# Hybrid attention step: modulated norm, projections, rope, softmax, gates and output projection

A Trainium2 kernel in Tile, and a series of changes to it. Each change is traced through the code, then its result is given.

The kernel normalises and modulates the tokens, projects them to queries, keys, values and gates, and runs 36 attention units followed by the output projection. Most fp32 operands are split into a high and a low F32R part, and the tensor engine adds their products in PSUM. `later(n, f)` queues a function n steps ahead in `agenda`, and `tick` runs the functions of the current step, so the order of the code follows from these delays. In a unit, `scores` makes or transposes the exponentials of a block, `values` accumulates them against the values in a bank of tag `C`, and `inverse`, `gated` and `parts` finish the unit. Tile inserts the semaphores and gives each tile a slot of its tag, such as the two slots of `sgl` or the single slot of `iv`.

## The inputs

The reference program's inputs, by name, type and shape:

~~~text
x_prompt: float32 [1, 128, 1024]
x_sample: float32 [1, 1024, 1024]
cache_k_a: float32 [1, 1, 128, 2, 64]
cache_v_a: float32 [1, 1, 128, 2, 64]
cache_k_b: float32 [1, 1, 128, 2, 64]
cache_v_b: float32 [1, 1, 128, 2, 64]
c: float32 [1, 1024]
c_ctx: float32 [1024]
w_mod: float32 [1, 1024, 3072]
b_mod: float32 [1, 3072]
norm_gain: float32 [1, 1024]
w_in: float32 [1, 1024, 2560]
qn_a: float32 [1, 64]
kn_a: float32 [1, 64]
qn_b: float32 [1, 64]
kn_b: float32 [1, 64]
sink_b: float32 [1, 8]
w_out: float32 [1, 1024, 1024]
~~~

## The kernel

This version passes the check below. Parts that the changes do not touch are left out, as marked.

~~~python
from contextlib import ExitStack
import numpy as np
import concourse.bass as bass
import concourse.tile as tile
from concourse import mybir
from concourse._compat import with_exitstack
F32 = mybir.dt.float32
F32R = mybir.dt.float32r
BF16 = mybir.dt.bfloat16
AF = mybir.ActivationFunctionType
ALU = mybir.AluOpType
AX = mybir.AxisListType
PSUM = bass.MemoryType.PSUM
DRAM = bass.MemoryType.DRAM
P = 128
D = 1024
KT = D // P
HD = 64
NT = 9
TOK = NT * P
NL = 8
GRID_W = 64
THETA = 10000.0
EPS = 1e-6
NEG = -1e30
CQ = {0: 0, 1: 1280}
CG = {0: 768, 1: 2048}
CKV = {0: 512, 1: 1792}
WRAW = 3
PROMPT_AT = 32
KS = (0, 1, 4, 5, 2, 3, 6, 7)
PL_DVE = (1, 2, 3)
SUMS_AT = 3
LAG = 3
LEAD = 4
EARLY = (0, 2)
LOADED = 4
NAT_AT = (0, 1, 2, 3)
NAT_FIRST = (0, 1, 2, 3)
MX_AT = (-4, -3, -2, -2, -1, 4, 5, 5, 7, 7, 8, 8)
MX_FIRST = (0, 1, 2, 2, 3, 4, 4, 5, 6, 6, 7, 8)
PH_DVE = 0
MX_END = 10
SPLIT_LAG = 2
WO_LATE = {12: 8, 13: 9, 11: 21, 14: 22, 15: 23}
WO_STEPS = ((0, 4, 4), (1, 5, 5), (2, 6), (3, 7), (4, 8, 6), (5, 9), (6, 11), (7, 12, 10), (8, 13), (9, 14), (10, 16))
TURN = 2
PUT_LOW = 2
QUERY_AT = (0, 2, 3, 6)
PAD = 2
SECOND_FROM = 5
WARM = (8, 4)
LOADLEAD = 5
OUTRATE = 2.5
PADRATE = 3
ADDED = (4, 9)
POOL_LO = ("gb",)
NOG = 5
PES = 3
GATE_LATE = 2
END_AT = (1, 4, 6, 9)
PROMPT_END = (2, 4, 5, 7)
QTS = 5
PROMPT_LEAD = 4
EX_AT = (2, 2, 5)
ROWS_AT = (1, 1, 4, 6)
KV_ORDER = [0] + list(range(1, NT))
GATE_AT = (3, 7)
QUERY_LAST = (0, 1, 2, 4)
CACHE_AT = 8
VC_AT = 6
ONES_AT = 14
KEY_AT = (1, 3, 4)
KEY_TURN = 3
KEYS = 3
AHEAD = 3
THIRDS = [(0, 512), (512, 768), (768, TOK)]
GROUP = (1, 2, 4)
def place(t):
    return (t - 1) % NT
def in_order(tc, engines=None):
    last = {}
    for ins in tc.nc.cur_bb.bb.instructions:
        e = ins.engine
        if engines is not None and e not in engines:
            continue
        if e in last:
            tc.add_manual_dep(ins, last[e].name,
                              mybir.DependencyInfo(mybir.DependencyClass.NoSync, mybir.DependencyReason.DATA),
                              reason="in_order")
        last[e] = ins
@with_exitstack
def hybrid_step(ctx, tc, x_prompt, x_sample, cache_k_a, cache_v_a, cache_k_b, cache_v_b,
# ... lines 94 to 100 left out
    dram = ctx.enter_context(tc.tile_pool(name="dram", bufs=1, space=DRAM))
    q_dram = [[dram.tile([P, 1024], F32, name=f"qd{t}_{m}") for m in range(2)] for t in range(NT)]
    g_dram = dram.tile([16 * HD, TOK], F32, name="gd")
    gate_row = dram.tile([2, D], F32, name="gate_row")
    r_dram = [dram.tile([4, P], F32, name=f"rd{i}") for i in range(2 * NL)]
    agenda = {}
    now = [0]
    def later(n, f):
        agenda.setdefault(now[0] + n, []).append(f)
    def tick():
        now[0] += 1
        for f in agenda.pop(now[0], ()):
            f()
    ps = ctx.enter_context(tc.tile_pool(name="ps", bufs=1, space=PSUM))
    BANKS = {"A": 2, "B": 2, "C": 2, "D": 1, "E": 1}
    turn = {"mm": 0, "tr": 0}
    mm_tags = ["BAAB"]
    def bank(tag, name):
        return ps.tile([P, 512], F32, tag=tag, name=name, bufs=BANKS[tag])
    def bank_mm(name):
        turn["mm"] += 1
        return bank(mm_tags[0][turn["mm"] % len(mm_tags[0])], name)
    def bank_tr(name):
        turn["tr"] += 1
        return bank("DE"[turn["tr"] % 2], name)
    cst = ctx.enter_context(tc.tile_pool(name="cst", bufs=1))
    ident_r = cst.tile([P, P], F32R, name="ident_r")
    ident_b = cst.tile([P, P], BF16, name="ident_b")
    few = ctx.enter_context(tc.tile_pool(name="few", bufs=1, side="right"))
    sink = few.tile([P, 8], F32, name="sink")
    nsink = few.tile([P, 8], F32, name="nsink")
    mhalf = few.tile([P, 8], F32, name="mhalf")
    nc.vector.memset(mhalf, -0.5)
    m_nat = [few.tile([P, 4], F32R, name=f"m_nat{i}") for i in range(2)]
    diag = few.tile([4, 4], F32, name="diag")
    few.tile([P, 8], F32, name="pad0")
    def rsqrt_mean(pool, ss, n, width, name):
        ms = pool.tile([P, width], F32, tag="ms", name=f"ms_{name}")
        nc.vector.tensor_scalar(ms, ss, 1.0 / n, EPS, op0=ALU.mult, op1=ALU.add)
        r = pool.tile([P, width], F32, tag="rs", name=f"rs_{name}")
        nc.gpsimd.tensor_tensor(r, ms, mhalf[:, :width], op=ALU.pow)
        return r
    p1 = ExitStack()
    hp = ctx.enter_context(tc.tile_pool(name="hT", bufs=1))
    h_tile = {}
    for i, (a, b) in enumerate(THIRDS):
        for lo in range(2):
            for c in range(0, KT, GROUP[i]):
                h_tile[lo, i, c] = hp.tile([P, GROUP[i], b - a], F32R, tag=f"h{lo}{i}{c}", name=f"h{lo}_{i}_{c}")
    def h_at(lo, i, k, to):
        c = k - k % GROUP[i]
        return h_tile[lo, i, c][:, k - c, to]
    def third(ts):
        for i, (a, b) in enumerate(THIRDS):
            if a <= ts.start and ts.stop <= b:
                return i, slice(ts.start - a, ts.stop - a)
    sm = p1.enter_context(tc.tile_pool(name="sm", bufs=1))
    gain4 = sm.tile([P, 4, HD], F32, name="gain4")
    gsw4 = sm.tile([P, 4, HD], F32, name="gsw4")
    a_mod = sm.tile([P, KT, 2], F32, name="a_mod")
    b_col = sm.tile([P, KT, 2], F32, name="b_col")
    silc = sm.tile([P, 16], F32, name="silc")
    sm.tile([P, 16], F32, name="pad1")
    wrp = p1.enter_context(tc.tile_pool(name="wr", bufs=WRAW))
    wp = p1.enter_context(tc.tile_pool(name="w", bufs=8))
    class Weights:
        def __init__(self, cols, tag):
            self.pools = [(wrp, WRAW)] * KT
            self.cols, self.tag, self.hi, self.lo, self.raw = cols, tag, [], [], []
        def load(self):
# ... lines 171 to 174 left out
            raw = pool.tile([P, 512], F32, tag="raw", name=f"raw{self.tag}_{k}", bufs=bufs)
# ... lines 176 to 180 left out
        def load_all(self):
            for _ in range(sum(n for _, n in set(self.pools))):
                self.load()
        def split(self, eng=None):
            k = len(self.hi)
            h = wp.tile([P, 512], F32R, tag="whi", name=f"whi{self.tag}_{k}")
            l = wp.tile([P, 512], F32R, tag="wlo", name=f"wlo{self.tag}_{k}")
            nc.scalar.copy(h, self.raw[k])
            eng = eng or (nc.gpsimd if self.tag in POOL_LO and k % 2 else nc.vector)
            eng.tensor_tensor(l, self.raw[k], h, op=ALU.subtract)
            self.hi.append(h)
            self.lo.append(l)
            self.load()
    W_QA = Weights([(CQ[0], 512)], "qa")
    W_QB = Weights([(CQ[1], 512)], "qb")
    W_GA = Weights([(CG[0], 512)], "ga")
    W_KV = Weights([(CKV[0], 256), (CKV[1], 256)], "kv")
    W_GB = Weights([(CG[1], 512)], "gb")
    def project(out, w, t, k):
        i, tok = third(slice(P * place(t), P * place(t) + P))
        nc.tensor.matmul(out, h_at(0, i, k, tok), w.hi[k], start=(k == 0), stop=False)
        nc.tensor.matmul(out, h_at(0, i, k, tok), w.lo[k], start=False, stop=False)
        nc.tensor.matmul(out, h_at(1, i, k, tok), w.hi[k], start=False, stop=(k == KT - 1))
    def gate_products(out, w, ch, ts, k, first=True, last=True, part=None):
        cs = slice(P * ch, P * ch + P)
        if part != 1:
            gate_high(out, w, cs, ts, k, first)
        if part != 0:
            i, to = third(ts)
            nc.tensor.matmul(out, w.hi[k][:, cs], h_at(1, i, k, to), start=False, stop=(k == KT - 1 and last))
    def gate_high(out, w, cs, ts, k, first):
        i, to = third(ts)
        nc.tensor.matmul(out, w.hi[k][:, cs], h_at(0, i, k, to), start=(k == 0 and first), stop=False)
        nc.tensor.matmul(out, w.lo[k][:, cs], h_at(0, i, k, to), start=False, stop=False)
# ... lines 215 to 229 left out
    sg_tile = []
    def put_gates(pg, m, ch, ts):
        n = ts.stop - ts.start
        sg = sg_tile[-1](f"sg{m}_{ch}_{ts.start}")[:, 0:n]
        nc.scalar.activation(sg, pg, AF.Silu)
        r0 = 512 * m + P * ch
        (nc.scalar, nc.sync)[m].dma_start(g_dram[r0 : r0 + P, ts], sg)
    def put_pair(pg, ch):
        sg = sg_tile[-1](f"sgp{ch}")
        nc.scalar.activation(sg, pg, AF.Silu)
        nc.scalar.dma_start(g_dram[P * ch : P * ch + 2 * P, 512:768].rearrange("(c p) n -> p c n", p=P),
                            sg.rearrange("p (c n) -> p c n", c=2))
    def gates(w, m, nxt, thirds):
        pieces = [(ch, slice(a, b)) for a, b in thirds for ch in range(4)]
        for ch, ts in pieces:
            pg = bank_mm(f"pg{m}_{ch}_{ts.start}")[:, 0 : ts.stop - ts.start]
            block(pg, lambda k: gate_products(pg, w, ch, ts, k), nxt, nxt and (ch, ts) == pieces[-1])
            later(1, lambda pg=pg, ch=ch, ts=ts: put_gates(pg, m, ch, ts))
            yield
    FIRST = [1, 2, 3, 4, 5, 6]
    with tc.tile_pool(name="st", bufs=2, side="right") as st:
        ident = st.tile([P, P], F32, name="ident", bufs=1)
# ... lines 252 to 255 left out
        colt = st.tile([P, 48], F32, name="colt", bufs=1)
        nc.sync.dma_start(colt, cols)
        st.tile([P, 16], F32, name="pad3", bufs=1)
        wm = []
        def load_wm(j):
            w = st.tile([P, KT, 2, P], F32, tag="wm", name=f"wm{j}", bufs=3)
            for ks in (slice(0, 4), slice(4, 8)) if j == 0 else (slice(0, 8),):
                nc.sync.dma_start(w[:, ks], w_mod_ss[j][:, ks])
            wm.append(w)
        nc.scalar.activation(silc, colt[:, 0:16], AF.Silu)
        bsc1 = st.tile([P, 8], F32, name="bsc1", bufs=1)
        st.tile([P, 24], F32, name="pad4", bufs=1)
        nc.vector.tensor_scalar(bsc1, colt[:, 32:40], 1.0, None, op0=ALU.add)
        sil2 = silc.rearrange("p (c k) -> p k c", c=2)
        sil32 = st.tile([P, KT, 32], F32, name="sil32", bufs=1)
# ... lines 271 to 273 left out
        def modulate_rows(j):
            pm = pmod[j] = bank_tr(f"pm{j}")
            for k in range(KT):
                a = 32 * (k % 4)
                nc.tensor.matmul(pm[a : a + 32, 0:256], sil32[:, k, :], wm[j][:, k].rearrange("p s n -> p (s n)"),
                                 start=(k < 4), stop=(k >= 4), tile_position=(0, a))
            mrows[j] = st.tile([P, 256], F32, tag="mrows", name=f"mrows{j}")
            (nc.scalar.copy if j > 1 else nc.vector.tensor_copy)(mrows[j], pm[:, 0:256])
        def modulate(j):
# ... lines 283 to 286 left out
            m4 = st.tile([P, 2, 2], F32, tag="m4", name=f"m4_{j}")
# ... lines 288 to 293 left out
        xT = st.tile([P, KT, TOK], F32, name="xT", bufs=1)
        def load_x(t):
            xn[t] = st.tile([P, D], F32, tag="xn", name=f"xn{t}", bufs=4)
            nc.sync.dma_start(xn[t], x_tile[t])
        def squares(t):
            sq = st.tile([P, D], BF16, tag="sq", name=f"sq{t}", bufs=1)
            ss = st.tile([P, 1], F32, tag="ss", name=f"ss{t}")
            nc.scalar.activation(sq, xn[t], AF.Square, accum_out=ss)
            ms = st.tile([P, 1], F32, tag="ms", name=f"msx{t}")
            nc.gpsimd.tensor_scalar(ms, ss, 1.0 / D, EPS, op0=ALU.mult, op1=ALU.add)
            rx[t] = st.tile([P, 1], F32, tag="rs", name=f"rsx{t}", bufs=4)
            nc.gpsimd.tensor_tensor(rx[t], ms, mhalf[:, 0:1], op=ALU.pow)
        def scaled(t):
            nc.vector.tensor_scalar(xn[t], xn[t], rx.pop(t), None, op0=ALU.mult)
        def turned_tile(t, tags, between=None):
            for c in range(2):
                if c and between:
                    between()
                px[t, c] = bank(tags[c], f"px{t}_{c}")
                for i in range(4):
                    k = 4 * c + i
                    nc.tensor.transpose(px[t, c][:, P * i : P * i + P], xn[t][:, P * k : P * k + P], ident)
        def keep(t, c, copy):
            at = slice(P * place(t), P * place(t) + P)
            copy(xT[:, 4 * c : 4 * c + 4, at], px.pop((t, c)).rearrange("p (k n) -> p k n", n=P))
        def modulated(j, t0, n, cond):
            w = P * n
            dst = slice(P * place(t0), P * place(t0) + w)
            i, to = third(dst)
            a, b = (x[:, j, cond : cond + 1] for x in (a_mod, b_col))
            hf = st.tile([P, 512], F32, tag="hf", name=f"hf{j}_{t0}", bufs=3)
            nc.scalar.activation(h_at(0, i, j, to), xT[:, j, dst], AF.Identity, scale=a, bias=b)
            nc.vector.tensor_scalar(hf[:, :w], xT[:, j, dst], a, b, op0=ALU.mult, op1=ALU.add)
            nc.gpsimd.tensor_tensor(h_at(1, i, j, to), hf[:, :w], h_at(0, i, j, to), op=ALU.subtract)
# ... lines 328 to 339 left out
        def warm(n):
            idle = bank("D", "idle")
            for _ in range(n):
                nc.tensor.matmul(idle, ident_b, ident_b.unsqueeze(1).to_broadcast([P, 4, P]), start=True, stop=True)
        second = [x for k in range(KT) for x in ((k, 7, 2, 0), (k, 0, 1, 1))]
        def first_gates(ch, k, part=None):
            gate_products(big[ch], W_GA, ch, slice(0, 512), k, part=part)
        def next_gates(ch, k):
            o = 256 * (ch % 2)
            gate_products(small[ch // 2][:, o : o + 256], W_GA, ch, slice(512, 768), k, ch % 2 == 0, ch % 2 == 1)
        def more():
            if second:
                modulated(*second.pop(0))
# ... lines 353 to 376 left out
        sg_tile.append(lambda n: st.tile([P, 512], F32, tag="sg", name=n))
        rest = {3: 7, 4: 8, 5: 0}
        for j in range(1, KT + 2):
# ... lines 380 to 433 left out
            if KT - 2 <= j < KT:
                raw = st.tile([P, KT, 2, P], F32, tag="wm", name=f"raw_qa{j}", bufs=3).rearrange(
# ... lines 436 to 460 left out
    def rope_products(pool, qn, nh, tab_c, tab_s, t, name, bufs=2):
        cb = tab_c[:, t - 1, :].unsqueeze(1).to_broadcast([P, nh, HD])
        ra = pool.tile([P, nh, HD], F32, tag="ra", name=f"ra_{name}", bufs=bufs)
        nc.vector.tensor_tensor(ra, qn, cb, op=ALU.mult)
        rb = pool.tile([P, nh, HD], F32, tag="rb", name=f"rb_{name}", bufs=bufs)
        rv = rb.rearrange("p h (b s f) -> p h b s f", s=2, f=16)
        qv = qn.rearrange("p h (b s f) -> p h b s f", s=2, f=16)
        sv = tab_s[:, t - 1, :].rearrange("p (b s f) -> p b s f", s=2, f=16)
        for s in range(2):
            nc.vector.tensor_tensor(rv[:, :, :, s, :], qv[:, :, :, 1 - s, :],
                                    sv[:, :, s, :].unsqueeze(1).to_broadcast([P, nh, 2, 16]), op=ALU.mult)
        return ra, rb
    def rope_tables(pool, which, wait):
        out = []
        for n, src, g in (("tcos", k_cos, gain4), ("tsin", k_sin, gsw4)):
            tab = pool.tile([P, NL, HD], F32, name=f"{n}{which}", bufs=1)
            nc.sync.dma_start(tab, src)
            later(wait, lambda tab=tab, g=g: nc.vector.tensor_tensor(
                tab, tab, g[:, which, :].unsqueeze(1).to_broadcast([P, NL, HD]), op=ALU.mult))
            out.append(tab)
        return out
    with tc.tile_pool(name="qt", bufs=2, side="right") as qt:
        for w in (W_QB, W_KV):
            w.pools = [(qt, KT)] * KT
        sil32 = qt.tile([P, KT, 32], F32, name="sil32g", bufs=1)
        nc.gpsimd.memset(sil32, 0.0)
        nc.vector.tensor_copy(sil32[:, :, 0:2], silc.rearrange("p (c k) -> p k c", c=2))
        wg, bg = [], []
        def gate_sum(n, pg):
            for a in range(0, P, 32):
                nc.vector.tensor_tensor(bg[n], pg[a : a + 2], bg[n], op=ALU.add)
            nc.sync.dma_start(gate_row[:, 512 * n : 512 * n + 512], bg[n])
        def gate_rows(n):
            pg = bank_mm(f"pgate{n}")
            for k in range(KT):
                a = 32 * (k % 4)
                nc.tensor.matmul(pg[a : a + 32], sil32[:, k, :], wg[2 * n + k // 4][:, k % 4, :],
                                 start=(k < 4), stop=(k >= 4), tile_position=(0, a))
            later(1, lambda: gate_sum(n, pg))
        def load_wg(i):
            n, b = divmod(i, 2)
            wg.append(qt.tile([P, 4, 512], F32, tag="wg", name=f"wg{i}"))
            nc.sync.dma_start(wg[i], w_mod_g[512 * b : 512 * b + 512, 512 * n : 512 * n + 512].rearrange(
                "(k p) n -> p k n", p=P))
        def query(pq, m, t, tabs, n=1):
# ... lines 506 to 508 left out
            def squares():
                sq = qt.tile([P, 8, HD], F32, tag="sq", name=f"sq{nm}")
                nc.scalar.activation(sq, pqv, AF.Square)
                ss = qt.tile([P, 8], F32, tag="ss", name=f"ss{nm}")
                nc.vector.tensor_reduce(ss, sq, axis=AX.X, op=ALU.add)
                v["r"] = rsqrt_mean(qt, ss, HD, 8, nm)
            def scale():
                qn = qt.tile([P, 8, HD], F32, tag="qn", name=f"qn{nm}")
                nc.vector.tensor_tensor(qn, pqv, v["r"].unsqueeze(2).to_broadcast([P, 8, HD]), op=ALU.mult)
                v["qn"] = qn
                if t:
                    v["rot"] = rope_products(qt, qn, 8, *tabs[m], t, nm)
            def rotated():
                qf = qt.tile([P, 4, 2, HD], F32, tag="qf", name=f"qf{nm}", bufs=3)
                out = qf.rearrange("p h g d -> p g h d")
                pair = lambda a: a.rearrange("p (g h) d -> p g h d", g=2)
                if t:
                    nc.vector.tensor_tensor(out, *(pair(a) for a in v["rot"]), op=ALU.add)
                else:
                    nc.vector.tensor_tensor(
                        out, pair(v["qn"]), gain4[:, 2 * m, :].unsqueeze(1).unsqueeze(1).to_broadcast([P, 2, 4, HD]),
                        op=ALU.mult)
                v["qf"] = qf
            def turned():
                ptq = bank_tr(f"pt{nm}")
                for h in range(4):
                    nc.tensor.transpose(ptq[:, P * h : P * h + P], v["qf"][:, h].rearrange("p g d -> p (g d)"),
                                        ident_r.bitcast(F32))
                qo = [qt.tile([P, 512], F32R, tag=f"qo{i}", name=f"qo{i}{nm}") for i in range(2)]
                nc.scalar.copy(qo[0], ptq)
                put(qo[0], 0)
                later(1, lambda: low(ptq, qo))
            def low(ptq, qo):
                nc.vector.tensor_tensor(qo[1], ptq, qo[0], op=ALU.subtract)
                later(PUT_LOW, lambda: put(qo[1], 1))
            def put(part, i):
                for g in range(2):
                    nc.scalar.dma_start(q_dram[t][m][64 * i : 64 * i + 64, 512 * g : 512 * g + 512],
                                       part[64 * g : 64 * g + 64].bitcast(F32))
            for d, f in zip(QUERY_LAST if (m, t) == (1, 0) else QUERY_AT, (squares, scale, rotated, turned)):
                later(n + d, f)
        tabs = {0: rope_tables(qt, 0, 2)}
        for m in range(2):
            w, nxt = ((W_QA, W_QB), (W_QB, W_KV))[m]
            ts = list(range(1, NT)) + [0]
            for t in ts:
                pq = bank_mm(f"pq{m}_{t}")
                if m == 1 and t in (ts[GATE_AT[0]], ts[GATE_AT[1]]):
                    gate_rows(len(wg) // 2 - 1)
                if (m, t) in ((0, ts[-2]), (1, ts[GATE_AT[0]])):
# ... lines 559 to 561 left out
                    if n == 0:
                        bgt = qt.tile([34, 512], F32, name="bg", bufs=1)
                    bg.append(bgt[32 * n : 32 * n + 2])
                    nc.sync.dma_start(bg[n], b_mod[:, 2 * D + 512 * n : 2 * D + 512 * n + 512].to_broadcast([2, 512]))
                if t == ts[-2]:
                    nxt.load_all()
                    if m == 0:
                        tabs[1] = rope_tables(qt, 2, 2)
                block(pq, lambda k: project(pq, w, t, k), nxt, t == ts[-1])
                query(pq, m, t, tabs)
        kc = gsw4
        vc = wrp.tile([P, 512], F32, tag="raw", name="vc")[:, 0:256].rearrange("p (m g d) -> p m g d", m=2, g=2)
        for m, (ck, cv) in enumerate(((cache_k_a, cache_v_a), (cache_k_b, cache_v_b))):
            nc.sync.dma_start(kc[:, 2 * m : 2 * m + 2, :], ck[0, 0])
            nc.sync.dma_start(vc[:, m], cv[0, 0])
        pks = []
        for t in KV_ORDER[:AHEAD]:
            pk = bank_mm(f"pk{t}")
            block(pk, lambda k: project(pk, W_KV, t, k), None, False)
            pks.append(pk)
        while agenda:
            tick()
    kv = ctx.enter_context(tc.tile_pool(name="kv", bufs=1, side="right"))
    kha = kv.tile([P, 2, 9, P], F32R, name="kha")
    kla = kv.tile([68, 2, 9, P], F32R, name="kla")
    khb = kv.tile([P, 2, 12, P], F32R, name="khb")
    klb = kv.tile([P, 2, 12, P], F32R, name="klb")
    khp = kv.tile([P, 4, P], F32R, name="khp")
    klp = kv.tile([P, 4, P], F32R, name="klp")
    v_hi = kv.tile([P, 2, 20, 2, HD], F32R, name="v_hi")
    ones_v = kv.tile([P, HD], F32R, name="ones_v")
    POS = [0, 2, 3, 5, 6, 8, 9, 11]
    def window(t):
        return (0 if t == 1 else POS[t - 2]), (12 if t == NL else POS[t] + 1)
    def split_values(src, j):
        nc.vector.tensor_tensor(v_hi[:, :, j : j + 2, 1, :], src, v_hi[:, :, j : j + 2, 0, :], op=ALU.subtract)
    with tc.tile_pool(name="kt", bufs=2) as kt:
        W_GB.pools[WRAW : WRAW + 2] = [(kt, 2)] * 2
        sg_tile.append(lambda n: kt.tile([P, 512], F32, tag="kh", name=n, bufs=KEYS))
        later(4, lambda: nc.gpsimd.tensor_scalar(ones_v, gain4[:, 0, :], 0.0, 1.0, op0=ALU.mult, op1=ALU.add))
        ones = ident_r.bitcast(F32)[64:68].unsqueeze(1)
        for out, n in ((kla[64:68].rearrange("p g b n -> p (g b) n"), 18), (klp[64:68, 0:2], 2)):
            later(ONES_AT, lambda out=out, n=n: nc.vector.tensor_scalar(
                out, ones.to_broadcast([4, n, P]), 0.0, 1.0, op0=ALU.mult, op1=ALU.add))
        tabs = []
        for n, src in (("kcos", k_cos), ("ksin", k_sin)):
            tabs.append(kt.tile([P, NL, HD], F32, name=n, bufs=1))
            nc.sync.dma_start(tabs[-1], src)
        def two(a):
            return a.unsqueeze(2).to_broadcast([P, 4, 2, HD])
        def put_keys(k2, blk, idx, nm, n):
            def turned():
                pt = bank_tr(f"pt{nm}")
                for i in range(4):
                    nc.tensor.transpose(pt[:, P * i : P * i + P], k2[:, i].rearrange("p a d -> p (a d)"),
                                        ident_r.bitcast(F32))
                p4 = pt.rearrange("p (i n) -> p i n", n=P)
                if blk < 0:
                    nc.scalar.copy(khp, p4)
                    low = [(klp[0:64, 0:2], p4[0:64, 0:2], khp[0:64, 0:2]), (klp[:, 2:4], p4[:, 2:4], khp[:, 2:4])]
                else:
                    nc.scalar.copy(kha[:, :, blk, :], p4[:, 0:2])
                    low = [(kla[0:64, :, blk, :], p4[0:64, 0:2], kha[0:64, :, blk, :])]
                    if blk == 0:
                        for g in range(2):
                            four = p4[:, 2 + g].unsqueeze(1).to_broadcast([P, 4, P])
                            nc.scalar.copy(khb[:, g, 1::3, :], four)
                            low.append((klb[:, g, 1::3, :], four, khb[:, g, 1::3, :]))
                    else:
                        at = POS[blk - 1]
                        nc.scalar.copy(khb[:, :, at, :], p4[:, 2:4])
                        low.append((klb[:, :, at, :], p4[:, 2:4], khb[:, :, at, :]))
                later(1, lambda: [nc.vector.tensor_tensor(*a, op=ALU.subtract) for a in low])
            later(n + KEY_TURN, turned)
        def put_values(src, t):
            j = 2 * t if t else 18
            nc.scalar.copy(v_hi[:, :, j : j + 2, 0, :], src)
            later(1, lambda: split_values(src, j))
        def key(pk, t, idx):
# ... lines 641 to 643 left out
            def squares():
                sq = kt.tile([P, 2, 2, HD], F32, tag="sq", name=f"sq{nm}", bufs=1)
                nc.scalar.activation(sq, pkv[:, :, 0], AF.Square)
                ss = kt.tile([P, 4], F32, tag="ss", name=f"ss{nm}")
# ... lines 648 to 650 left out
                if t == 0:
                    vn = kt.tile([P, 4, HD], F32, name="vn", bufs=1).rearrange("p (m g) d -> p m g d", m=2)
# ... lines 653 to 655 left out
            def scale():
                kn = kt.tile([P, 4, HD], F32, tag="kn", name=f"kn{nm}", bufs=1)
                for m in range(2):
                    for g in range(2):
                        i = 2 * m + g
                        nc.vector.scalar_tensor_tensor(kn[:, i], pkv[:, m, 0, g], v["r"][:, i : i + 1],
                                                       gain4[:, 2 * m + 1, :], op0=ALU.mult, op1=ALU.mult)
                v["kn"] = kn
                if t:
                    v["rot"] = rope_products(kt, kn, 4, *tabs, t, nm, 1)
            def final():
                k2 = kt.tile([P, 4, 2, HD], F32, tag="kh", name=f"k2{nm}", bufs=KEYS)
# ... lines 668 to 677 left out
        def tick_now():
            for f in agenda.pop(now[0], ()):
                f()
        def cached():
            k2 = kt.tile([P, 4, 2, HD], F32, tag="kh", name="k2c", bufs=KEYS)
            nc.scalar.copy(k2, two(kc))
            put_keys(k2, 0, 0, "c", 0)
            tick_now()
# ... lines 686 to 699 left out
        later(1, lambda: sg_tile.append(lambda n: wrp.tile([P, 512], F32, tag="raw", name=n)))
# ... lines 701 to 703 left out
    qs = ctx.enter_context(tc.tile_pool(name="qs", bufs=2, side="right"))
    qs.tile([P, 8], F32, name="pad2", bufs=1)
    qp = ctx.enter_context(tc.tile_pool(name="qp", bufs=2, side="right"))
    units = [(t, m, g) for t in range(1, NT) for g in range(2) for m in range(2)]
    units[PROMPT_AT:PROMPT_AT] = [(0, m, g) for g in range(2) for m in range(2)]
    NU = len(units)
# ... lines 710 to 712 left out
    def u_load(i):
        t, m, g = units[i]
        more = i % QTS > 3
        qt_ = (qp2[0] if more else qp).tile([P, 512], F32R, tag="qt", name=f"qt{i}", bufs=QTS - 4 if more else 4)
        nc.sync.dma_start(qt_.bitcast(F32), q_dram[t][m][:, 512 * g : 512 * g + 512])
        qtile[i] = qt_
    def max_items(i):
        t, m, g = units[i]
        out = []
        def item(h, b):
            if h == 0 and b == 0:
                mxtile[i] = qs.tile([P, 4, 3], F32, tag="mx", name=f"mx{i}", bufs=3)
# ... lines 725 to 735 left out
        def finish():
            qb_ = qp.tile([68, 512], F32R, tag="qb", name=f"qb{i}", bufs=2)
# ... lines 738 to 741 left out
            if t > 0:
                m4 = qs.tile([P, 4], F32, tag="m4", name=f"m4{i}", bufs=3)
# ... lines 744 to 748 left out
        def transpose():
            pt = bank("A", f"ptm{i}")
            nc.tensor.transpose(pt[0:4, 0:P].bitcast(F32R), m_nat[i // 2 % 2], ident_r)
            nc.vector.tensor_tensor(qbtile[i][64:68, :].rearrange("p (h n) -> p h n", h=4),
                                    pt[0:4, 0:P].unsqueeze(1).to_broadcast([4, 4, P]),
                                    diag.unsqueeze(2).to_broadcast([4, 4, P]), op=ALU.mult)
# ... lines 755 to 758 left out
    def weight_items(i):
        t, m, g = units[i]
        v = {}
        def small(name):
            return qs.tile([P, 4], F32, tag=name, name=f"{name}{i}")
        def first(n):
            if t:
                penat[i] = qp2[0].tile([P, 4, 512], F32, tag="pen", name=f"pen{i}")[:, :, 0:n]
            else:
                penat[i] = w3.tile([P, 512], F32, tag="pe", name=f"pen{i}", bufs=PES).rearrange(
                    "p (h n) -> p h n", h=4)
            for x in ("nm", "sum", "ex", "inv"):
                v[x] = small(x)
        def exp(h, s, scale):
            nc.scalar.activation(penat[i][:, h], s, AF.Exp, bias=v["nm"][:, h : h + 1], scale=scale,
                                 accum_out=v["sum"][:, h : h + 1])
# ... lines 775 to 799 left out
        def finish():
            nc.gpsimd.tensor_tensor(v["ex"], v["nm"], sink[:, 4 * g : 4 * g + 4], op=ALU.add)
            if t:
                later(EX_AT[0], sinks)
                later(EX_AT[1], total)
                later(EX_AT[2], divide)
            else:
                sinks()
                later(1, total)
                later(1, divide)
        def sinks():
            nc.scalar.activation(v["ex"], v["ex"], AF.Exp)
        def total():
            nc.gpsimd.tensor_tensor(v["sum"], v["sum"], v["ex"], op=ALU.add)
# ... lines 814 to 823 left out
        def turned():
            v["pt"] = bank("A", f"pti{i}")[0:4, 0:P]
            nc.tensor.transpose(v["pt"], v["inv"], ident_r.bitcast(F32))
        def put():
            iv = spare[0:4, 512 : 512 + P]
            nc.scalar.copy(iv, v["pt"])
            nc.sync.dma_start(r_dram[i // 2], iv)
        def rows():
            v["rows"] = spare[:, 512:768].rearrange("p (c n) -> p c n", c=2)
            for s in range(2):
                nc.sync.dma_start(v["rows"][HD * s : HD * s + HD],
                                  r_dram[i // 2].rearrange("(c s) n -> s c n", s=2)[s : s + 1].to_broadcast([HD, 2, P]))
        return ([lambda h=h: item(h) for h in range(4)] if t else [prompt]), finish
    wo_raw, wo_parts, wo_big = {}, {}, {}
    STAGE = {0: (1, 0, 7), 1: (0, 0, 7), 2: (1, 0, 6), 3: (0, 0, 6), 4: (1, 0, 7), 5: (0, 0, 7), 6: (1, 0, 7),
             7: (0, 1, 6), 8: (1, 1, 6), 9: (1, 1, 4), 10: (0, 1, 6)}
    def h_slot(lo, i, c, name):
        t = hp.tile([P, GROUP[i], THIRDS[i][1] - THIRDS[i][0]], F32R, tag=f"h{lo}{i}{c}", name=name)
        return t.rearrange("p k n -> p (k n)")
    def load_wo(i, pool=None):
        n, k = divmod(i, KT)
        if i in STAGE:
            wo_raw[i] = h_slot(*STAGE[i], f"wraw{i}").bitcast(F32)
        else:
            wo_raw[i] = pool.tile([P, 512], F32, tag="yt", name=f"wraw{i}")
        nc.sync.dma_start(wo_raw[i], w_out[P * k : P * k + P, 512 * n : 512 * n + 512])
    def wo_place(lo, i):
        if i < 8:
            return h_slot(lo, 0, i, f"wo{lo}_{i}")
        if i < 12:
            return h_slot(lo, 1, 2 * (i - 8), f"wo{lo}_{i}")
        a, o = divmod(4 * lo + i - 12, 3)
        if a not in wo_big:
            wo_big[a] = h_slot(a // 2, 2, 4 * (a % 2), f"wo_big{a}")
        return wo_big[a][:, 512 * o : 512 * o + 512]
    def split_wo(i):
        raw = wo_raw.pop(i)
        hi, lo = (wo_place(j, i) for j in range(2))
        wo_parts[i] = hi, lo
        nc.vector.tensor_copy(hi, raw)
        (nc.gpsimd if i % 2 else nc.vector).tensor_tensor(lo, raw, hi, op=ALU.subtract)
    mask = qp.tile([P, 512], BF16, name="mask", bufs=1)
    mask32 = wrp.tile([P, 512], F32, tag="raw", name="mask32")
# ... lines 867 to 874 left out
    def wo_step(i, *then):
        split_wo(i)
        for j in then:
            load_wo(j)
    for i in range(4):
        load_wo(i)
    for i, at, *then in WO_STEPS:
        later(at, lambda i=i, then=then: wo_step(i, *then))
    for n, _ in enumerate(gb):
        if n == 4:
            for i in (7, 8, 9):
# ... lines 886 to 892 left out
    qp2.append(ctx.enter_context(tc.tile_pool(name="qp2", bufs=1, side="right")))
    w3 = ctx.enter_context(tc.tile_pool(name="w3", bufs=4, side="right"))
# ... lines 895 to 899 left out
    ogp = ctx.enter_context(tc.tile_pool(name="ogp", bufs=NOG, side="right"))
    w2 = ctx.enter_context(tc.tile_pool(name="w2", bufs=2, side="right"))
    acc_tile = [w2.tile([P, 512], F32, name=f"acc{c}", bufs=1) for c in range(2)]
    def blocks(t, m, g):
        if t == 0:
            k = (khp[:, g, :], klp[0:68, g, :]) if m == 0 else 0
            return [(k, v_hi[:, m, 18 + g])]
        if m == 0:
            return [((kha[:, g, b, :], kla[:, g, b, :]), v_hi[:, 0, 2 * b + g]) for b in range(9)]
        p0, p1_ = window(t)
        at = {p: b + 1 for b, p in enumerate(POS)}
        return [(p - p0, v_hi[:, 1, 2 * at.get(p, 0) + g]) for p in range(p0, p1_)]
    pvb, og = {}, {}
    nsl = [0]
    outq, held = [], [0]
    def load_gate(i):
        if i < NU:
            t, m, g = units[i]
            sgl[i] = w2.tile([P, 2, P], F32, tag="sgl", name=f"sgl{i}")
            h0 = HD * (8 * m + 4 * g)
            nc.sync.dma_start(
                sgl[i], g_dram[h0 : h0 + 4 * HD, P * place(t) : P * place(t) + P].rearrange("(c p) n -> p c n", p=P))
    def parts_tiles(i, b):
        return [w3.tile([P, 512], F32R, tag=n, name=f"{n}{i}_{b}") for n in ("ph", "pl")]
    def scores(i, b, blk):
        t, m, g = units[i]
        s = bank("B", f"st{i}_{b}")
        ph, pl = parts_tiles(i, b)
        if m == 1:
            o = P * blk[0]
            for h in range(4):
                nc.tensor.transpose(s[:, P * h : P * h + P], penat[i][:, h, o : o + P], ident_r.bitcast(F32))
            nc.scalar.copy(ph, s)
            later(1, lambda: nc.vector.tensor_tensor(pl, s, ph, op=ALU.subtract))
            return ph, pl
        kh, kl = blk[0]
        nc.tensor.matmul(s, kh, qtile[i], start=True, stop=False)
        nc.tensor.matmul(s, kl, qbtile[i], start=False, stop=True)
        pe = w3.tile([P, 512], F32, tag="pe", name=f"pe{i}_{b}", bufs=PES)
        nc.scalar.activation(pe, s, AF.Exp)
        if i == 0 and b < PH_DVE:
            nc.vector.tensor_copy(ph, pe)
        else:
            nc.scalar.copy(ph, pe)
        if b in PL_DVE:
            later(1, lambda: nc.vector.tensor_tensor(pl, pe, ph, op=ALU.subtract))
        else:
            nc.gpsimd.tensor_tensor(pl, pe, ph, op=ALU.subtract)
        if t == 0:
            later(2, lambda: row_sums(i, ph, pl))
        else:
            later(1, lambda: add_up(i, b, pe))
        return ph, pl
    adding, scaled = {}, {}
    def add_up(i, b, pe):
        c = b >= ADDED[0]
        eng = (nc.gpsimd, nc.vector)[c]
        if b in (0, ADDED[0]):
            adding[i, c] = pe
            return
        acc = acc_tile[c]
        eng.tensor_tensor(acc, adding[i, c], pe, op=ALU.add)
        adding[i, c] = acc
        if b < 8:
            return
        nc.vector.tensor_tensor(acc, acc, adding[i, 0], op=ALU.add)
        hi, lo = parts_tiles(i, 9)
        later(1, lambda: nc.scalar.copy(hi, acc))
        later(2, lambda: nc.vector.tensor_tensor(lo, acc, hi, op=ALU.subtract))
        later(SUMS_AT, lambda: row_sums(i, hi, lo))
    def row_sums(i, *parts):
        ss = bank("A", f"ss{i}")
        for j, a in enumerate(parts):
            nc.tensor.matmul(ss[0:HD], ones_v, a, start=(j == 0), stop=(j == 1))
        iv = w2.tile([P, 2 * P], F32, tag="iv", name=f"iv{i}", bufs=1)
        def inverse():
            for s in range(2):
                h = slice(HD * s, HD * s + HD)
                nc.scalar.activation(iv[h].rearrange("p (c n) -> p c n", c=2),
                                     ss[0:HD].rearrange("p (c s n) -> p s c n", s=2, n=P)[:, s], AF.Ln)
            nc.scalar.activation(iv, iv, AF.Exp, scale=-1.0)
            if t:
                scale()
        def scale():
            nc.gpsimd.tensor_tensor(sgl[i], sgl[i], iv.rearrange("p (c n) -> p c n", c=2), op=ALU.mult)
        t = units[i][0]
        if t == 0:
            scaled[i] = scale
        later(1, inverse)
    def values(i, b, last, blk, ph, pl):
        t, m, g = units[i]
        _, vh = blk
        if b == 0:
            pvb[i] = bank("C", f"pv{i}")
        pv = pvb[i]
        two = vh.rearrange("p s d -> p (s d)")
        nc.tensor.matmul(pv, two, ph, start=(b == 0), stop=False)
        nc.tensor.matmul(pv, two, pl, start=False, stop=last)
        if not last:
            return
        v = {}
        def inverse():
            v["rs"] = w2.tile([64, 512], F32, tag="rs", name=f"rs{i}", bufs=1)
            nc.scalar.copy(v["rs"], pv[64:128, :])
        def gated():
            rs = v["rs"]
            o = 768 + 256 * (i % 3)
            of = spare[:, o : o + 256].rearrange("p (c n) -> p c n", c=2)
            pvv = pv[0:64, :].rearrange("p (c s n) -> p c s n", s=2, n=P)
            srv = rs.rearrange("p (c s n) -> p c s n", s=2, n=P)
            for s in range(2):
                nc.vector.tensor_tensor(of[64 * s : 64 * s + 64], pvv[:, :, s, :], srv[:, :, s, :],
                                        op=ALU.add)
            if i in scaled:
                scaled[i]()
            nc.gpsimd.tensor_tensor(of, of, sgl.pop(i), op=ALU.mult)
            later(GATE_LATE, lambda: load_gate(i + 2))
            v["of"] = of
        def parts():
            while held[0] == NOG:
                outq.pop(0)()
            held[0] += 1
            oh = ogp.tile([P, 2, P], F32R, tag="ogh", name=f"ogh{i}")
            ol = ogp.tile([P, 2, P], F32R, tag="ogl", name=f"ogl{i}")
            nc.scalar.copy(oh, v["of"])
            og[t, 2 * m + g] = oh, ol
            later(1, lambda: nc.gpsimd.tensor_tensor(ol, v["of"], oh, op=ALU.subtract))
        ends = END_AT if t else PROMPT_END
        for n, f in zip(ends, (inverse, gated, parts)):
            later(n, f)
        if m == 1:
            later(ends[3], lambda: outq.extend(out_items(t, g)))
    po, yt, gt = {}, {}, {}
    def load_sum(t, n):
        hs = slice(512 * n, 512 * n + 512)
        yt[n] = w2.tile([P, 512], F32, tag="yt", name=f"yt{t}_{n}")
        nc.sync.dma_start(yt[n], x_tile[t][:, hs])
        gt[n] = gate[n]
        if t == 0:
            gt[n] = w3.tile([P, 512], F32, tag="pe", name=f"gt{n}", bufs=PES)
            nc.sync.dma_start(gt[n], gate_row[1:2, hs].to_broadcast([P, 512]))
    def out_items(t, g):
        last = t == units[-1][0]
        def mm(n, k, p):
            if k == KS[0] and p == 0:
                po[n] = bank("DE"[n], f"po{t}_{n}")
            if n == 0 and k == KS[4] and p == 0:
                for j in range(2):
                    load_sum(t, j)
            oh, ol = (a[:, k % 2, :] for a in og[t, k // 2])
            a, lo = ((oh, 0), (oh, 1), (ol, 0))[p]
            nc.tensor.matmul(po[n], a, wo_parts[KT * n + k][lo], start=(k == KS[0] and p == 0),
                             stop=(k == KS[-1] and p == 2))
            if n == 1 and k % 2 == 1 and p == 2:
# ... lines 1054 to 1068 left out
    due = {}
    def put(s, f):
        due.setdefault(s, []).append(f)
    for i, (t, m, g) in enumerate(units):
# ... lines 1073 to 1137 left out
def _layout(c, c_ctx, norm_gain, b_mod, w_mod):
    cols = np.concatenate([a.reshape(-1, P) for a in (c, c_ctx, norm_gain, b_mod)]).T
    w = w_mod[0].reshape(KT, P, 3, KT, P)
    ss = np.stack([w[:, :, 1], w[:, :, 0]], axis=2).transpose(3, 1, 0, 2, 4)
    return {"cols": cols, "w_mod_ss": ss, "w_mod_g": w_mod[0][:, 2 * D :]}
_INS = ["x_prompt", "x_sample", "cache_k_a", "cache_v_a", "cache_k_b", "cache_v_b", "cols", "w_mod_ss", "w_mod_g",
        "b_mod", "w_in", "qn_a", "kn_a", "qn_b", "kn_b", "sink_b", "w_out"]
_OUTS = [((1, 128, 1024), "float32"), ((1, 1024, 1024), "float32")] + [((1, 1, 128, 2, 64), "float32")] * 4
def kernel(**inputs):
# ... lines 1147 to 1156 left out
    for name, a in given.items():
        a = _np.ascontiguousarray(a)
        arrays[f"in_{name}_dram"] = a
        args.append(nc.dram_tensor(f"in_{name}_dram", a.shape, _mybir.dt.from_np(a.dtype), kind="ExternalInput").ap())
    for i, (shape, dtype) in enumerate(_OUTS):
        dt = _mybir.dt.from_np(_np.dtype(dtype))
        args.append(nc.dram_tensor(f"out_{i}_dram", shape, dt, kind="ExternalOutput").ap())
# ... lines 1164 to 1168 left out
~~~

## The check

Each version is built for the chip and then run in the instruction-level simulator with its race detector on. The run must end, and the outputs must be finite and agree with the reference within bounds. A version can fail by a data race (a PSUM bank conflict among them), a semaphore race, a deadlock, NaN or inf, wrong values, a read of memory that it has not written, or a refusal by the build. The simulator fills memory that was never written with NaN and refuses most reads of bytes that still belong to an earlier tile. Tile gives a tile its slot at its first write; tiles of one tag take their slots in the order in which the code first writes them, while other ready work may be reordered; a deadlock over slots is found when the kernel is built.

## Change 1, to the kernel above

This one passes the check and is taken as given; some later changes start from it.

~~~diff
--- before.py
+++ after.py
@@ -30,7 +30,7 @@
 PROMPT_AT = 32
 KS = (0, 1, 4, 5, 2, 3, 6, 7)
 PL_DVE = (1, 2, 3)
-SUMS_AT = 3
+SUMS_AT = (1, 2, 4)
 LAG = 3
 LEAD = 4
 EARLY = (0, 2)
@@ -55,8 +55,8 @@
 PADRATE = 3
 ADDED = (4, 9)
 POOL_LO = ("gb",)
-NOG = 5
-PES = 3
+NOG = 4
+PES = 4
 GATE_LATE = 2
 END_AT = (1, 4, 6, 9)
 PROMPT_END = (2, 4, 5, 7)
@@ -962,11 +962,17 @@
         adding[i, c] = acc
         if b < 8:
             return
-        nc.vector.tensor_tensor(acc, acc, adding[i, 0], op=ALU.add)
-        hi, lo = parts_tiles(i, 9)
-        later(1, lambda: nc.scalar.copy(hi, acc))
-        later(2, lambda: nc.vector.tensor_tensor(lo, acc, hi, op=ALU.subtract))
-        later(SUMS_AT, lambda: row_sums(i, hi, lo))
+        hi = []
+        def whole():
+            nc.gpsimd.tensor_tensor(acc, acc, adding[i, 0], op=ALU.add)
+        def high():
+            hi.append(parts_tiles(i, 9))
+            nc.scalar.copy(hi[0][0], acc)
+        def low():
+            nc.gpsimd.tensor_tensor(hi[0][1], acc, hi[0][0], op=ALU.subtract)
+        whole()
+        for n, f in zip(SUMS_AT, (high, low, lambda: row_sums(i, *hi[0]))):
+            later(n, f)
     def row_sums(i, *parts):
         ss = bank("A", f"ss{i}")
         for j, a in enumerate(parts):
~~~

## Change 2, on top of change 1

~~~diff
--- before.py
+++ after.py
@@ -30,14 +30,14 @@
 PROMPT_AT = 32
 KS = (0, 1, 4, 5, 2, 3, 6, 7)
 PL_DVE = (1, 2, 3)
-SUMS_AT = (1, 2, 4)
+SUMS_AT = (1, 2, 5)
 LAG = 3
 LEAD = 4
 EARLY = (0, 2)
 LOADED = 4
 NAT_AT = (0, 1, 2, 3)
 NAT_FIRST = (0, 1, 2, 3)
-MX_AT = (-4, -3, -2, -2, -1, 4, 5, 5, 7, 7, 8, 8)
+MX_AT = (-4,-4,-3,-3,-2,-2,-1,-1,4,5,7,8)
 MX_FIRST = (0, 1, 2, 2, 3, 4, 4, 5, 6, 6, 7, 8)
 PH_DVE = 0
 MX_END = 10
@@ -55,8 +55,8 @@
 PADRATE = 3
 ADDED = (4, 9)
 POOL_LO = ("gb",)
-NOG = 4
-PES = 4
+NOG = 5
+PES = 3
 GATE_LATE = 2
 END_AT = (1, 4, 6, 9)
 PROMPT_END = (2, 4, 5, 7)
@@ -946,11 +946,11 @@
         else:
             nc.gpsimd.tensor_tensor(pl, pe, ph, op=ALU.subtract)
         if t == 0:
-            later(2, lambda: row_sums(i, ph, pl))
+            later(5, lambda: row_sums(i, ph, pl))
         else:
             later(1, lambda: add_up(i, b, pe))
         return ph, pl
-    adding, scaled = {}, {}
+    adding, scaling = {}, {}
     def add_up(i, b, pe):
         c = b >= ADDED[0]
         eng = (nc.gpsimd, nc.vector)[c]
@@ -984,13 +984,7 @@
                 nc.scalar.activation(iv[h].rearrange("p (c n) -> p c n", c=2),
                                      ss[0:HD].rearrange("p (c s n) -> p s c n", s=2, n=P)[:, s], AF.Ln)
             nc.scalar.activation(iv, iv, AF.Exp, scale=-1.0)
-            if t:
-                scale()
-        def scale():
-            nc.gpsimd.tensor_tensor(sgl[i], sgl[i], iv.rearrange("p (c n) -> p c n", c=2), op=ALU.mult)
-        t = units[i][0]
-        if t == 0:
-            scaled[i] = scale
+            scaling[i] = iv.rearrange("p (c n) -> p c n", c=2)
         later(1, inverse)
     def values(i, b, last, blk, ph, pl):
         t, m, g = units[i]
@@ -1016,11 +1010,16 @@
             for s in range(2):
                 nc.vector.tensor_tensor(of[64 * s : 64 * s + 64], pvv[:, :, s, :], srv[:, :, s, :],
                                         op=ALU.add)
-            if i in scaled:
-                scaled[i]()
-            nc.gpsimd.tensor_tensor(of, of, sgl.pop(i), op=ALU.mult)
+            v["of"] = of
+            if t and m == 0:
+                later(1, gate_on)
+            else:
+                gate_on()
+        def gate_on():
+            if m == 0:
+                nc.gpsimd.tensor_tensor(sgl[i], sgl[i], scaling.pop(i), op=ALU.mult)
+            nc.gpsimd.tensor_tensor(v["of"], v["of"], sgl.pop(i), op=ALU.mult)
             later(GATE_LATE, lambda: load_gate(i + 2))
-            v["of"] = of
         def parts():
             while held[0] == NOG:
                 outq.pop(0)()
~~~

Scaling by the inverse sums moves into a new `gate_on`, one step later for sample units with `m == 0`, while `SUMS_AT`, `MX_AT`, `NOG`, `PES` and the prompt's `row_sums` delay change. Two things are to be checked: whether `inverse` has set `scaling[i]` before `gate_on` pops it for every `m == 0` unit, and whether the single `iv` slot is read by `gate_on` before the next unit's `inverse` writes it.

Call s the step in which a sample unit's block 8 goes through `scores`, at one block a step; `LAG = 3` puts its `values` in s+3. `add_up` runs in s+1, `row_sums` in s+6 and `inverse` in s+7, where `scaling[i]` is set. `gated` also falls in s+7 by `END_AT[1]`, and `later(1, gate_on)` moves the pop to s+8, one step before `parts` copies `v["of"]` in s+9. A prompt unit scored in q has `row_sums` in q+5, `inverse` in q+6, and `gated` with its direct `gate_on` in q+7. Every pop finds its entry.

`iv` has `bufs=1`. Sample units with m == 0 end at least twelve blocks apart, so the next `inverse` comes after s+8. Behind unit 30 stands unit 31, whose `window(8)` runs from 9 to 12, three blocks. Unit 32 is therefore scored no earlier than s+4, and its `inverse` is no earlier than s+10. Unit 34 comes two units later, which puts its `inverse` at q+8 or after, behind the read in q+7. In each case the reader stands before the next writer.

Verdict: it passes the check.

Result: the version passed the check.

## Change 3, on top of change 1

~~~diff
--- before.py
+++ after.py
@@ -29,15 +29,15 @@
 WRAW = 3
 PROMPT_AT = 32
 KS = (0, 1, 4, 5, 2, 3, 6, 7)
-PL_DVE = (1, 2, 3)
-SUMS_AT = (1, 2, 4)
+PL_DVE = (1,2,3)
+SUMS_AT = (0,1,2,4)
 LAG = 3
 LEAD = 4
 EARLY = (0, 2)
 LOADED = 4
 NAT_AT = (0, 1, 2, 3)
 NAT_FIRST = (0, 1, 2, 3)
-MX_AT = (-4, -3, -2, -2, -1, 4, 5, 5, 7, 7, 8, 8)
+MX_AT = (-4,-4,-3,-3,-2,-2,-1,-1,4,5,7,8)
 MX_FIRST = (0, 1, 2, 2, 3, 4, 4, 5, 6, 6, 7, 8)
 PH_DVE = 0
 MX_END = 10
@@ -53,7 +53,7 @@
 LOADLEAD = 5
 OUTRATE = 2.5
 PADRATE = 3
-ADDED = (4, 9)
+ADDED = (4,9)
 POOL_LO = ("gb",)
 NOG = 4
 PES = 4
@@ -970,8 +970,7 @@
             nc.scalar.copy(hi[0][0], acc)
         def low():
             nc.gpsimd.tensor_tensor(hi[0][1], acc, hi[0][0], op=ALU.subtract)
-        whole()
-        for n, f in zip(SUMS_AT, (high, low, lambda: row_sums(i, *hi[0]))):
+        for n, f in zip(SUMS_AT, (whole, high, low, lambda: row_sums(i, *hi[0]))):
             later(n, f)
     def row_sums(i, *parts):
         ss = bank("A", f"ss{i}")
~~~

The call of `whole` becomes a queued item with delay 0 as the first of four `SUMS_AT` entries, and `MX_AT` places more of the max items early. Two things are to be checked: whether the `whole` that `add_up` queues with `later(0)` is run before `high` reads `acc`, and whether the max items at their new steps find free banks and leave `qbtile[i]` complete before its unit's `scores`.

`tick` adds one to `now[0]` and then loops over the list that `agenda.pop(now[0], ())` returned. `add_up` for b = 8 is an entry of that list, so `later(0, f)` puts `whole` into a fresh list under a key already taken out. The next `tick` asks for the following key. `tick_now`, which reads the current key, is called in `cached`, in the key section. `high`, `low` and `row_sums` follow one, two and four steps later with no `whole` before them.

Under `ADDED = (4,9)`, `acc` is `acc_tile[1]`, the sum of `pe` for blocks 4 to 8. Blocks 0 to 3 stay in `adding[i, 0]`, unread. `ss` thus holds five blocks of nine. Scores are shifted by the row's maximum; for a query whose maximum lies in blocks 0 to 3 and whose other terms underflow, the sum is 0. `AF.Ln` in `inverse` then gives minus infinity; unit 0 is the first unit to run it.

`MX_AT` keeps twelve entries, each no later than before and the last still 8, so `qbtile[i]` is not delayed, and its banks are waited for by Tile.

Verdict: it produces NaN or inf.

Result: the version produced NaN or inf.

~~~text
NonfiniteError: dt.float32@ss0_3599_set:[[512, 64], [256, 2], [1, 128]]_acted has 8768 nonfinite elements, 53.515625%
~~~

## Change 4, on top of change 2

~~~diff
--- before.py
+++ after.py
@@ -29,15 +29,15 @@
 WRAW = 3
 PROMPT_AT = 32
 KS = (0, 1, 4, 5, 2, 3, 6, 7)
-PL_DVE = (1, 2, 3)
-SUMS_AT = (1, 2, 5)
+PL_DVE = (1,2,3,4)
+SUMS_AT = (2, 3, 5)
 LAG = 3
 LEAD = 4
 EARLY = (0, 2)
 LOADED = 4
 NAT_AT = (0, 1, 2, 3)
 NAT_FIRST = (0, 1, 2, 3)
-MX_AT = (-4,-4,-3,-3,-2,-2,-1,-1,4,5,7,8)
+MX_AT = (-4, -3, -2, -2, -1, 4, 5, 5, 7, 7, 8, 8)
 MX_FIRST = (0, 1, 2, 2, 3, 4, 4, 5, 6, 6, 7, 8)
 PH_DVE = 0
 MX_END = 10
@@ -53,9 +53,9 @@
 LOADLEAD = 5
 OUTRATE = 2.5
 PADRATE = 3
-ADDED = (4, 9)
+ADDED = 5
 POOL_LO = ("gb",)
-NOG = 5
+NOG = 4
 PES = 3
 GATE_LATE = 2
 END_AT = (1, 4, 6, 9)
@@ -899,7 +899,8 @@
         nc.sync.dma_start(gate[n], gate_row[0:1, 512 * n : 512 * n + 512].to_broadcast([P, 512]))
     ogp = ctx.enter_context(tc.tile_pool(name="ogp", bufs=NOG, side="right"))
     w2 = ctx.enter_context(tc.tile_pool(name="w2", bufs=2, side="right"))
-    acc_tile = [w2.tile([P, 512], F32, name=f"acc{c}", bufs=1) for c in range(2)]
+    acc = w2.tile([P, 512], F32, name="acc", bufs=1)
+    acc_parts = [w2.tile([P, 512], F32R, name=f"acc{n}", bufs=1) for n in ("h", "l")]
     def blocks(t, m, g):
         if t == 0:
             k = (khp[:, g, :], klp[0:68, g, :]) if m == 0 else 0
@@ -952,26 +953,15 @@
         return ph, pl
     adding, scaling = {}, {}
     def add_up(i, b, pe):
-        c = b >= ADDED[0]
-        eng = (nc.gpsimd, nc.vector)[c]
-        if b in (0, ADDED[0]):
-            adding[i, c] = pe
-            return
-        acc = acc_tile[c]
-        eng.tensor_tensor(acc, adding[i, c], pe, op=ALU.add)
-        adding[i, c] = acc
+        if b:
+            (nc.vector if b >= ADDED else nc.gpsimd).tensor_tensor(acc, adding.pop(i), pe, op=ALU.add)
+        adding[i] = acc if b else pe
         if b < 8:
             return
-        hi = []
-        def whole():
-            nc.gpsimd.tensor_tensor(acc, acc, adding[i, 0], op=ALU.add)
-        def high():
-            hi.append(parts_tiles(i, 9))
-            nc.scalar.copy(hi[0][0], acc)
-        def low():
-            nc.gpsimd.tensor_tensor(hi[0][1], acc, hi[0][0], op=ALU.subtract)
-        whole()
-        for n, f in zip(SUMS_AT, (high, low, lambda: row_sums(i, *hi[0]))):
+        hi, lo = acc_parts
+        for n, f in zip(SUMS_AT, (lambda: nc.scalar.copy(hi, acc),
+                                  lambda: nc.gpsimd.tensor_tensor(lo, acc, hi, op=ALU.subtract),
+                                  lambda: row_sums(i, hi, lo))):
             later(n, f)
     def row_sums(i, *parts):
         ss = bank("A", f"ss{i}")
@@ -985,7 +975,10 @@
                                      ss[0:HD].rearrange("p (c s n) -> p s c n", s=2, n=P)[:, s], AF.Ln)
             nc.scalar.activation(iv, iv, AF.Exp, scale=-1.0)
             scaling[i] = iv.rearrange("p (c n) -> p c n", c=2)
-        later(1, inverse)
+        if units[i][0]:
+            later(1, inverse)
+        else:
+            inverse()
     def values(i, b, last, blk, ph, pl):
         t, m, g = units[i]
         _, vh = blk
~~~

Row sums now accumulate in one `acc` with dedicated `acc_parts`, prompt units run `inverse` directly inside `row_sums`, and `PL_DVE`, `SUMS_AT`, `MX_AT` and `NOG` change. Two things are to be checked: whether `acc` and `acc_parts` are fully read for one unit before another unit writes them, and whether each prompt unit's `gate_on` reads `iv` before the next `inverse` writes that single slot.

Let block 8 of a sample unit be scored in step s, at one block a step. `add_up` writes `acc` last in s+1. The copy to `hi` reads it in s+3, the subtract reads `acc` and `hi` in s+4, and `row_sums` reads both parts in s+6. The m == 1 unit between has at least three blocks, so block 1 of the next m == 0 unit is scored no earlier than s+5 and its `add_up` writes `acc` no earlier than s+6. `hi` is written again no earlier than s+15. Prompt units use `ph` and `pl` instead. Both parts are F32R tiles, like `ones_v`, and their extra 2048 bytes per partition equal what the fifth `ogh`/`ogl` pair gave back.

Unit 30 runs `inverse` in s+7 and `gate_on` in s+8. Unit 32, scored in q, no earlier than s+4, writes `iv` in q+5, at s+9 or after. Its `gate_on` comes in q+7, and unit 34 writes no earlier than q+7. That write waits for the slot, while `gate_on` of 32 reads only `sgl[32]`, its own `iv` and its own `of`. The scalar work behind these, `iv` and the copy to `rs`, stands in q+5, ahead of unit 34's write, and nothing of unit 34 feeds it, so the wait ends.

Verdict: it passes the check.

Result: the version passed the check.

## Change 5, on top of change 2

~~~diff
--- before.py
+++ after.py
@@ -30,14 +30,14 @@
 PROMPT_AT = 32
 KS = (0, 1, 4, 5, 2, 3, 6, 7)
 PL_DVE = (1, 2, 3)
-SUMS_AT = (1, 2, 5)
+SUMS_AT = (1,3,6)
 LAG = 3
 LEAD = 4
 EARLY = (0, 2)
 LOADED = 4
 NAT_AT = (0, 1, 2, 3)
 NAT_FIRST = (0, 1, 2, 3)
-MX_AT = (-4,-4,-3,-3,-2,-2,-1,-1,4,5,7,8)
+MX_AT = (-4, -3, -2, -2, -1, 4, 5, 5, 7, 7, 8, 8)
 MX_FIRST = (0, 1, 2, 2, 3, 4, 4, 5, 6, 6, 7, 8)
 PH_DVE = 0
 MX_END = 10
@@ -946,7 +946,7 @@
         else:
             nc.gpsimd.tensor_tensor(pl, pe, ph, op=ALU.subtract)
         if t == 0:
-            later(5, lambda: row_sums(i, ph, pl))
+            later(2, lambda: row_sums(i, ph, pl))
         else:
             later(1, lambda: add_up(i, b, pe))
         return ph, pl
~~~

`SUMS_AT` becomes (1,3,6), `MX_AT` returns to its earlier list, and prompt units queue `row_sums` after two steps instead of five. Two things are to be checked: whether `inverse` sets `scaling[i]` before `gate_on` pops it for each sample unit with `m == 0`, and whether the last such unit's `gate_on` reads `iv` before the first prompt unit's `inverse` writes the same slot.

Let unit 30, the last sample unit with m == 0, score block 8 in step s, at one block a step. `add_up` is in s+1, `row_sums` in s+7 and `inverse` in s+8. With `LAG = 3`, `gated` is in s+7 and `gate_on` in s+8. In s+7 `row_sums` was queued before `gated`, so `inverse` enters the list of s+8 first, and `scaling[30]` exists when popped.

Unit 31 has `window(8)` from 9 to 12, three blocks, so unit 32 is scored in s+4. Its `row_sums` comes in s+6 and its `inverse` in s+7, a step before that of unit 30. Slots go by first write, so unit 32 takes the only `iv` slot and unit 30's `Ln` waits for it.

That slot is freed by `gate_on` of 32, which needs `sgl[32]`. Its load needs one of two `sgl` slots, held by units 30 and 31. `gate_on` of 31 stands behind that of 30 on gpsimd, in the order `in_order` chains. `gate_on` of 30 reads unit 30's `iv`, which is still waiting. The circle is closed.

Verdict: it deadlocks.

Result: the version deadlocked.

~~~text
DeadlockException: Deadlock detected!
Tile sgl32_8166 (needed by I-8167, InstDMACopy from kernel.py::920) is waiting for a slot of tag 'sgl' of pool 'w2' (bufs=2); all of that tag's slots are held by sgl30_7883, sgl31_7929.
Tile iv30_8111 (needed by I-8129, InstActivation from kernel.py::984) is waiting for a slot of tag 'iv' of pool 'w2' (bufs=1); all of that tag's slots are held by iv32_8070.
Tile pv33_8160 (needed by I-8161, InstMatmult from kernel.py::996) is waiting for a slot of tag 'C' of pool 'ps' (bufs=2); all of that tag's slots are held by pv31_8057, pv32_8126.
If the tiles on a line above must be live at the same time, raise bufs= for their tag or give some of them another tag.
  line 1169, in kernel: with _tile.TileContext(nc) as tc:
~~~

## Change 6, on top of change 1

~~~diff
--- before.py
+++ after.py
@@ -30,7 +30,7 @@
 PROMPT_AT = 32
 KS = (0, 1, 4, 5, 2, 3, 6, 7)
 PL_DVE = (1, 2, 3)
-SUMS_AT = (1, 2, 4)
+SUMS_AT = (0, 1, 2, 4)
 LAG = 3
 LEAD = 4
 EARLY = (0, 2)
@@ -55,8 +55,8 @@
 PADRATE = 3
 ADDED = (4, 9)
 POOL_LO = ("gb",)
-NOG = 4
-PES = 4
+NOG = 5
+PES = 3
 GATE_LATE = 2
 END_AT = (1, 4, 6, 9)
 PROMPT_END = (2, 4, 5, 7)
@@ -970,8 +970,7 @@
             nc.scalar.copy(hi[0][0], acc)
         def low():
             nc.gpsimd.tensor_tensor(hi[0][1], acc, hi[0][0], op=ALU.subtract)
-        whole()
-        for n, f in zip(SUMS_AT, (high, low, lambda: row_sums(i, *hi[0]))):
+        for n, f in zip(SUMS_AT, (whole, high, low, lambda: row_sums(i, *hi[0]))):
             later(n, f)
     def row_sums(i, *parts):
         ss = bank("A", f"ss{i}")
~~~

The call of `whole` becomes a queued item with delay 0 ahead of `high`, `low` and `row_sums`, while `NOG` becomes 5 and `PES` becomes 3. Two things are to be checked: whether three `pe` slots suffice for the readers of each tile, `add_up` included, and whether the entry that `later(0)` makes while `tick` is running `add_up` is executed before `high` copies `acc`.

A sample block's `pe` written in step x is read by the copy to `ph`, by the subtract for `pl` in x or x+1, and by `add_up` in x+1. For b = 0 and b = 4 the tile waits in `adding` until the next block's `add_up`, in x+2. At one block a step, three slots hold the tiles of x, x+1 and x+2, and the tile of x+3 gets the one released. Place one holds.

`tick` first raises `now[0]`, then pops that key and walks the popped list. `add_up` for b = 8 runs from this list, so `later(0, f)` opens a new list under the key just removed, and the next `tick` looks one key further. `high` then copies `acc` without `whole`. `acc` is `acc_tile[1]`, which holds blocks 4 to 8 only; blocks 0 to 3 remain in `adding[i, 0]`.

`row_sums` therefore puts five of nine blocks into `ss`. Scores are shifted by each row's maximum, so a query whose maximum lies in blocks 0 to 3 and whose remaining terms underflow has a sum of 0. `AF.Ln` in `inverse` turns that into minus infinity; unit 0 is the first unit to run it.

Verdict: it produces NaN or inf.

Result: the version produced NaN or inf.

~~~text
NonfiniteError: dt.float32@ss0_3590_set:[[512, 64], [256, 2], [1, 128]]_acted has 8768 nonfinite elements, 53.515625%
~~~
